# Index-query projection: merged high/low moving operand over a full PSUM bank, with the two halves added on evacuation

A Trainium2 kernel in raw Bass, reviewed for correctness before it was run.

## The reference

~~~python
import jax, jax.numpy as jnp
from jax import lax
import numpy as np
D_MODEL = 2048
BATCH = 1
SEQ = 256
DEPTH = 1
N_META = 16
EPS = 1e-6
HG_HEADS = 8
HG_KDIM = 128
HG_VDIM = 128
HG_WIDTH_K = HG_HEADS * HG_KDIM
HG_WIDTH_V = HG_HEADS * HG_VDIM
HG_CHUNK = 64
AT_HEADS = 8
AT_HDIM = 128
AT_WIDTH = AT_HEADS * AT_HDIM
IDX_HEADS = 16
IDX_HDIM = 64
IDX_TOPK_MAX = 256
Q_BLOCK = 128
D_FF = 5632
CONV_W = 3
IN_SIZES = (HG_WIDTH_K, HG_WIDTH_K, HG_WIDTH_V, HG_WIDTH_V,
            AT_WIDTH, AT_WIDTH, AT_WIDTH,
            IDX_HEADS * IDX_HDIM, IDX_HDIM, IDX_HEADS,
            D_MODEL, D_MODEL)
D_IN = sum(IN_SIZES)
kernel_name = "hgrn2_dsa_gated_hybrid_block"
def rmsnorm(x, w):
    xf = x.astype(jnp.float32)
    y = xf * lax.rsqrt(jnp.mean(xf * xf, axis=-1, keepdims=True) + EPS)
    return (y * w.astype(jnp.float32)).astype(x.dtype)
def split_cols(z, sizes):
    offs = []
    acc = 0
    for s in sizes[:-1]:
        acc += s
        offs.append(acc)
    return jnp.split(z, offs, axis=-1)
def hgrn2_mix(q_raw, f_raw, i_raw, g_raw, lb, norm_w):
    B, T, _ = q_raw.shape
    f32 = jnp.float32
    H, dk, dv, C = HG_HEADS, HG_KDIM, HG_VDIM, HG_CHUNK
    q = jax.nn.silu(q_raw.astype(f32))
    z = f_raw.astype(f32)
    lbf = lb.astype(f32)
    lf = jnp.log(lbf + (1.0 - lbf) * jax.nn.sigmoid(z))
    kc = (1.0 - lbf) * jax.nn.sigmoid(-z)
    v = i_raw.astype(f32)
    pad = (-N_META) % C
    Tp = T + pad
    N = Tp // C
    def to_chunks(a, d):
        a = jnp.pad(a, ((0, 0), (pad, 0), (0, 0)))
        return a.reshape(B, N, C, H, d).transpose(1, 0, 3, 2, 4)
    mask = jnp.tril(jnp.ones((C, C), dtype=bool))
    def step(S, inp):
        qc, kcc, vc, lfc = inp
        b = jnp.cumsum(lfc, axis=2)
        o_inter = jnp.einsum('bhtd,bhde->bhte', qc * jnp.exp(b), S)
        diff = b[:, :, :, None, :] - b[:, :, None, :, :]
        decay = jnp.exp(jnp.where(mask[None, None, :, :, None], diff, -jnp.inf))
        A = jnp.einsum('bhtd,bhtsd,bhsd->bhts', qc, decay, kcc)
        o = o_inter + jnp.einsum('bhts,bhse->bhte', A, vc)
        b_last = b[:, :, -1:, :]
        S = jnp.exp(b_last[:, :, 0, :])[..., None] * S + jnp.einsum(
            'bhsd,bhse->bhde', kcc * jnp.exp(b_last - b), vc)
        return S, o
    S0 = jnp.zeros((B, H, dk, dv), f32)
    _, o = lax.scan(step, S0, (to_chunks(q, dk), to_chunks(kc, dk),
                               to_chunks(v, dv), to_chunks(lf, dk)))
    o = o.transpose(1, 0, 3, 2, 4).reshape(B, Tp, H, dv)[:, pad:]
    o = rmsnorm(o, norm_w) * jax.nn.silu(g_raw.astype(f32).reshape(B, T, H, dv))
    return o.reshape(B, T, H * dv).astype(q_raw.dtype)
def causal_dwconv(u, w, b):
    Cn = u.shape[-1]
    y = lax.conv_general_dilated(u, w[:, None, :].astype(u.dtype), window_strides=(1,),
                                 padding=[(CONV_W - 1, 0)],
                                 dimension_numbers=('NWC', 'WIO', 'NWC'),
                                 feature_group_count=Cn)
    return y + b.astype(u.dtype)
def dsa_mix(q, k, v, qi, ki, wi, topk):
    B, T, _ = q.shape
    f32 = jnp.float32
    q = q.reshape(B, T, AT_HEADS, AT_HDIM)
    k = k.reshape(B, T, AT_HEADS, AT_HDIM)
    v = v.reshape(B, T, AT_HEADS, AT_HDIM)
    qi = qi.reshape(B, T, IDX_HEADS, IDX_HDIM)
    wi = wi * (IDX_HEADS ** -0.5)
    nb = -(-T // Q_BLOCK)
    Tq = nb * Q_BLOCK
    def blocks(a):
        a = jnp.pad(a, [(0, 0), (0, Tq - T)] + [(0, 0)] * (a.ndim - 2))
        return a.reshape((B, nb, Q_BLOCK) + a.shape[2:]).swapaxes(0, 1)
    key_pos = jnp.arange(T)
    gather = jax.vmap(lambda a, i: a[i])
    def block(inp):
        bi, qb, qib, wib = inp
        qpos = bi * Q_BLOCK + jnp.arange(Q_BLOCK)
        causal = key_pos[None, :] <= qpos[:, None]
        s_idx = jnp.einsum('bqhd,bsd->bqhs', qib, ki) * (IDX_HDIM ** -0.5)
        score = jnp.einsum('bqh,bqhs->bqs', wib, jax.nn.relu(s_idx)).astype(f32)
        score = jnp.where(causal[None], score, -jnp.inf)
        _, sel = lax.top_k(score, topk)
        valid = sel <= qpos[None, :, None]
        k_sel = gather(k, sel)
        v_sel = gather(v, sel)
        logits = jnp.einsum('bqhd,bqkhd->bqhk', qb, k_sel).astype(f32) * (AT_HDIM ** -0.5)
        logits = jnp.where(valid[:, :, None, :], logits, -jnp.inf)
        p = jax.nn.softmax(logits, axis=-1).astype(v.dtype)
        return jnp.einsum('bqhk,bqkhd->bqhd', p, v_sel)
    out = lax.map(block, (jnp.arange(nb), blocks(q), blocks(qi), blocks(wi)))
    return out.swapaxes(0, 1).reshape(B, Tq, AT_WIDTH)[:, :T]
def setup_inputs(seed: int = 0) -> dict:
    key = jax.random.key(seed)
    ks = jax.random.split(key, 20)
    nrm = jax.random.normal
    f32 = jnp.float32
    def gain(k, shape):
        return 1.0 + 0.02 * nrm(k, shape, f32)
    return {
        "x": nrm(ks[0], (BATCH, SEQ, D_MODEL), f32),
        "meta_tokens": nrm(ks[1], (N_META, D_MODEL), f32),
        "attn_norm_w": gain(ks[2], (DEPTH, D_MODEL)),
        "w_in": nrm(ks[3], (DEPTH, D_MODEL, D_IN), f32) * D_MODEL ** -0.5,
        "hgrn_lb_logits": 0.5 * nrm(ks[4], (DEPTH + 1, HG_WIDTH_K), f32),
        "hgrn_norm_w": gain(ks[5], (DEPTH, HG_VDIM)),
        "idx_k_norm_w": gain(ks[6], (DEPTH, IDX_HDIM)),
        "w_branch_hgrn": nrm(ks[7], (DEPTH, HG_WIDTH_V, D_MODEL), f32) * HG_WIDTH_V ** -0.5,
        "w_branch_dsa": nrm(ks[8], (DEPTH, AT_WIDTH, D_MODEL), f32) * AT_WIDTH ** -0.5,
        "w_out": nrm(ks[9], (DEPTH, D_MODEL, D_MODEL), f32) * D_MODEL ** -0.5,
        "ffn_norm_w": gain(ks[10], (DEPTH, D_MODEL)),
        "w_ffn_gate": nrm(ks[11], (DEPTH, D_MODEL, D_FF), f32) * D_MODEL ** -0.5,
        "w_ffn_up": nrm(ks[12], (DEPTH, D_MODEL, D_FF), f32) * D_MODEL ** -0.5,
        "ffn_conv_w": nrm(ks[13], (DEPTH, CONV_W, D_FF), f32) * CONV_W ** -0.5,
        "ffn_conv_b": 0.01 * nrm(ks[14], (DEPTH, D_FF), f32),
        "w_ffn_down": nrm(ks[15], (DEPTH, D_FF, D_MODEL), f32) * D_FF ** -0.5,
        "final_norm_w": gain(ks[16], (D_MODEL,)),
    }
def reference(x, meta_tokens, attn_norm_w, w_in, hgrn_lb_logits, hgrn_norm_w, idx_k_norm_w,
              w_branch_hgrn, w_branch_dsa, w_out, ffn_norm_w, w_ffn_gate, w_ffn_up,
              ffn_conv_w, ffn_conv_b, w_ffn_down, final_norm_w):
    B, L, _ = x.shape
    topk = min(IDX_TOPK_MAX, L // 4)
    meta = jnp.broadcast_to(meta_tokens.astype(x.dtype)[None], (B, N_META, D_MODEL))
    h = jnp.concatenate([meta, x], axis=1)
    lbs = jnp.cumsum(jax.nn.softmax(hgrn_lb_logits.astype(jnp.float32), axis=0), axis=0)
    for l in range(DEPTH):
        u = rmsnorm(h, attn_norm_w[l])
        z = u @ w_in[l]
        hq, hf, hi, hg, aq, ak, av, iq, ik, iw, ga, gb = split_cols(z, IN_SIZES)
        y_h = hgrn2_mix(hq, hf, hi, hg, lbs[l], hgrn_norm_w[l])
        y_a = dsa_mix(aq, ak, av, iq, rmsnorm(ik, idx_k_norm_w[l]), iw, topk)
        m = (jax.nn.sigmoid(ga) * (y_h @ w_branch_hgrn[l])
             + jax.nn.sigmoid(gb) * (y_a @ w_branch_dsa[l]))
        h = h + m @ w_out[l]
        u = rmsnorm(h, ffn_norm_w[l])
        a = causal_dwconv(u @ w_ffn_gate[l], ffn_conv_w[l], ffn_conv_b[l])
        h = h + (jax.nn.silu(a) * (u @ w_ffn_up[l])) @ w_ffn_down[l]
    return rmsnorm(h, final_norm_w)[:, N_META:]
_drawn_inputs = setup_inputs
def setup_inputs(seed=0):
    import zlib
    import numpy as np
    out = dict(_drawn_inputs(seed))
    spreads = {}
    factors = {'attn_norm_w': 2.87,
     'hgrn_lb_logits': 2.773,
     'hgrn_norm_w': 6.902,
     'idx_k_norm_w': 3.861,
     'ffn_norm_w': 3.937,
     'ffn_conv_b': 28.5,
     'final_norm_w': 8.42}
    for name, (base, spread) in spreads.items():
        noise = np.random.default_rng([zlib.crc32(name.encode()), seed]).standard_normal(out[name].shape)
        drawn = base * np.exp(spread * noise) if base else spread * noise
        out[name] = __import__('jax').numpy.asarray(drawn.astype(out[name].dtype))
    for name, factor in factors.items():
        out[name] = (out[name] * factor).astype(out[name].dtype)
    return out
~~~

## The kernel before

This version passed the check below.

Parts that the change does not touch are left out, as marked.

~~~python
from contextlib import ExitStack
import concourse.bass as bass
from concourse import mybir
F32 = mybir.dt.float32
F32R = mybir.dt.float32r
ACT = mybir.ActivationFunctionType
ALU = mybir.AluOpType
AX = mybir.AxisListType
ds = bass.ds
P = 128
D = 2048
KT = D // P
META, SEQ = 16, 256
T = META + SEQ
T0 = META - 2
TQ = T - T0
HEADS = 8
FF = 5632
FT = FF // P
FH = FT // 2
CH = 16
IDXH = 16
TOPK = 64
EPS = 1e-6
SCALE = float(P) ** -0.5
BIG = 2.0 ** 100
FUTURE = -2.0 ** 126
TAKEN = -2.0 ** 127
KEYS = 64 + IDXH
EARLY = 7
U_KI = 0
U_IQ = U_KI + 2
U_QFI = U_IQ + 8
U_GATE = U_QFI + 24
U_ATT = U_GATE + 32
U_G = U_ATT + 24
U_MERGE = U_G + 8
U_OUT = U_MERGE + 16
U_FF = U_OUT + 16
U_DOWN = U_FF + 2 * FH
U_FF2 = U_DOWN + FH
U_DOWN2 = U_FF2 + 2 * FH
U_END = U_DOWN2 + FH
C_HQ, C_HG, C_AQ, C_IQ, C_IK, C_IW, C_GA, C_GB = 0, 3072, 4096, 7168, 8192, 8256, 8272, 10320
V_ATTN, V_FFN, V_LB0, V_LB1, V_HGN, V_IDXK, V_CB = 0, 16, 32, 40, 48, 49, 50
V_A = 94
V_C0, V_C1, V_B = 0, 44, 88
V_C2, V_C = 0, 44
LEVELS = 8
TURN_AT = (21, 22, 23, 24, 25, 27, 28, 29)
OUTPUT_AT = (22, 23, 24, 25, 27, 28, 29, 30)
END = META + P
ZB = HEADS * T * 4
class Steps:
    def __init__(self, sem):
        self.sem, self.base, self.per, self.i, self.j = sem, 0, 0, None, 0
    def enter(self, i, per):
        self.base, self.i, self.per, self.j = self.base + self.j, i, per, 0
    def leave(self, times):
        assert self.j == self.per, (self.j, self.per)
        self.base, self.i, self.j = self.base + self.per * times, None, 0
    def value(self):
        return self.base + self.j if self.i is None else self.i * self.per + (self.base + self.j)
    def link(self, eng, ins):
        ins.then_inc(self.sem, 1)
        self.j += 1
        eng.wait_ge(self.sem, self.value())
def hybrid_block(nc, x, meta_tokens, attn_norm_w, w_in, hgrn_lb_logits, hgrn_norm_w, idx_k_norm_w,
                 w_branch_hgrn, w_branch_dsa, w_out, ffn_norm_w, w_ffn_gate, w_ffn_up,
                 ffn_conv_w, ffn_conv_b, w_ffn_down, final_norm_w, out):
    ctx = ExitStack()
    with ctx:
        SLAB = 212832
        ctx.enter_context(nc.sbuf_tensor("slab", [P, SLAB // 4], F32))
        ORIGIN = 16512
        def at(name, offset, shape, dt=F32):
            size = 4
            for n in shape[1:]:
                size *= n
            assert offset + size <= SLAB, (name, offset + size)
            return nc.alloc_sbuf_tensor_at(name, shape, dt, offset=ORIGIN + offset, align_bytes=8)
        raw = [at(f"raw{i}", 16384 * i, [P, KT, 256]) for i in range(2)]
        raw_b = [t[:].rearrange("p (b k) c -> p b k c", b=2) for t in raw]
        raw_d = [t[:].rearrange("p (a g) c -> p a (g c)", a=4) for t in raw]
        w_hi = [at(f"w_hi{i}", 32768 + 8192 * i, [P, KT, P], F32R) for i in range(4)]
        w_lo = [at(f"w_lo{i}", 65536 + 8192 * i, [P, KT, P], F32R) for i in range(4)]
        down_hi, down_lo = ([t[:].rearrange("p (a g) c -> p a (g c)", a=4) for t in w] for w in (w_hi, w_lo))
        UA = 98304
        u_hi = at("u_hi", UA, [P, KT, T], F32R)
        u_lo = at("u_lo", UA + 17408, [P, KT, T], F32R)
        u2_hi = at("u2_hi", UA, [P, KT, TQ], F32R)
        u2_lo = at("u2_lo", UA + 17408, [P, KT, TQ], F32R)
        R = [133120 + ZB * j for j in range(9)]
        m_hi = at("m_hi", R[0], [P, KT, TQ], F32R)
        m_lo = at("m_lo", R[0] + 16512, [P, KT, TQ], F32R)
        BIAS = R[8] + 64
        STG = R[8] + 2304
        CON = STG + 4112
        x_tok = [at(f"x_tok{i}", R[0] + 8192 * i, [P, D]) for i in range(3)]
        junk = at("junk", R[0] + 24576, [P, D])
        junk2 = at("junk2", R[0] + 32768, [P, D])
        vec_rows = at("vec_rows", R[7], [P, 3, P])
        diag = at("diag", R[4] + 6144, [P, 3 * P])
        u_meta = at("u_meta", R[4] + 7680, [P, KT, META])
        x_rs = at("x_rs", R[7] + 7680, [P, T])
        z_qf = at("z_qf", R[0], [P, 2 * HEADS, T])
        z_q, z_k = z_qf[:, 0:HEADS, :], z_qf[:, HEADS:2 * HEADS, :]
        z_v = at("z_v", R[2], [P, HEADS, T])
        logs = at("logs", R[4], [P, HEADS, T])
        k_sig = at("k_sig", R[3], [P, HEADS, T])
        sig = at("sig", R[5], [P, HEADS, T])
        iq = at("iq", R[6], [P, 8, TQ])
        k_raw = at("k_raw", R[5], [P, T])
        k_sq = at("k_sq", R[5] + 1088, [P, T])
        k_rs = at("k_rs", R[5] + 2176, [P, T])
        iw_raw = at("iw_raw", R[5] + 3264, [P, TQ])
        relu = [[at(f"relu{a}{t}", R[7] + 1088 * (2 * a + t), [P, T]) for t in range(2)] for a in range(2)]
        score = [at(f"score{t}", R[7] + 4352 + 1088 * t, [P, T]) for t in range(2)]
        top8 = at("top8", R[7] + 6528, [P, 8])
        ki = at("ki", R[7] + 6592, [P, T])
        xs = [at(f"xs{a}", R[5 + a], [P, 2, HEADS, P]) for a in range(2)]
        xq_all = at("xq_all", R[5], [P, HEADS, SEQ])
        k_meta = at("k_meta", R[5] + 8192, [P, HEADS, CH])
        intra_meta = at("intra_meta", R[6], [P, 2, TQ])
        intra = [at(f"intra{g}", (R[7], R[3])[g], [P, 4, 3, P]) for g in range(2)]
        v_tok = [at(f"v_tok{a}", R[4] + 1024 * a, [P, 2, P]) for a in range(2)]
        v_meta = at("v_meta", R[4] + 2048, [P, 2, P])
        masks = at("masks", STG, [P, 7, P])
        anti = at("anti", STG + 3584, [P, P])
        z_att = at("z_att", R[4], [P, 24, T])
        iq_st = [at(f"iq_st{a}", STG + 1024 * a, [P, SEQ]) for a in range(2)]
        gate_st = [at(f"gate_st{a}", R[3] + 6144 + 1032 * a, [P, TQ]) for a in range(2)]
        qkv_st = at("qkv_st", STG, [P, 3, T])
        probs = at("probs", R[7], [P, 2, T])
        v_keys = at("v_keys", R[7] + 2176, [P, 3, P])
        p_rows = at("p_rows", R[7] + 3712, [P, CH + TQ + END])
        p_last, p_first = p_rows[:, 0:CH], p_rows[:, CH:CH + TQ]
        p_next = p_rows[:, CH + TQ:CH + TQ + END]
        probs2 = at("probs2", R[7] + 6792, [2, CH])
        stat = at("stat", R[7] + 6880, [P, 12])
        ya_hi = at("ya_hi", R[4], [P, HEADS, TQ], F32R)
        ya_lo = at("ya_lo", R[5], [P, HEADS, TQ], F32R)
        z_g = at("z_g", R[3], [P, HEADS, TQ])
        o_sq = at("o_sq", R[0], [P, HEADS, TQ])
        o_rs = at("o_rs", R[1], [P, HEADS, TQ])
        yh_hi = at("yh_hi", UA, [P, HEADS, TQ], F32R)
        yh_lo = at("yh_lo", UA + 8704, [P, HEADS, TQ], F32R)
        gates = [at(f"gates{a}", R[6] + 2064 * a, [P, 2, TQ]) for a in range(4)]
        HRES = R[0] + 2 * FH * SEQ * 4
        h_res = at("h_res", HRES, [P, KT, TQ])
        x_sh = [at(f"x_sh{a}", (BIAS, R[4])[a], [P, 4, SEQ]) for a in range(2)]
        xt = [at(f"xt{a}", BIAS + 4096 + 1024 * a, [P, SEQ]) for a in range(2)]
        xm_sh = at("xm_sh", R[7] + 5184, [P, KT, 32])
        xm = at("xm", R[4] + 4096, [P, KT, 32])
        h_sh = [at(f"h_sh{a}", R[4] + 6144 + 1024 * a, [P, SEQ]) for a in range(4)]
# ... lines 156 to 181 left out
        ps = [ctx.enter_context(nc.psum_tensor(f"ps{i}", [P, 512], F32)) for i in range(8)]
        gate_spill = nc.dram_tensor("gate_spill", (P, 2 * KT, TQ), F32).ap()
        h_spill = nc.dram_tensor("h_spill", (SEQ, D), F32).ap()
        def sem(name):
            return ctx.enter_context(nc.semaphore(name))
# ... lines 187 to 333 left out
        N_PANELS = U_END // 2
# ... lines 335 to 423 left out
        def _(pool):
# ... lines 425 to 436 left out
            pool.tensor_tensor(w_lo[0][:, 8:KT, 0:KEYS], raw[0][:, 8:KT, 0:KEYS], w_hi[0][:, 8:KT, 0:KEYS].bitcast(F32),
                               ALU.subtract).then_inc(lo_ready, 2)
            for j in range(2):
                pool.wait_ge(z_free, U_IQ + j + 3)
                pool.tensor_copy(iq_st[j][:], iq[:, j, 2:TQ]).then_inc(iq_staged, 1)
            pool.wait_ge(z_free, U_QFI + 2)
            with pool.Fori(1, 4) as i:
                for j in range(2):
# ... lines 445 to 453 left out
            for t in range(2):
                pool.wait_ge(chosen, t + 1)
                w = END + P * t
                pool.affine_select(out=bias[:, t, 0:w], in_=bias[:, t, 0:w], compare_op=ALU.is_ge, fill=-BIG,
                                   base=META + P * t, pattern=[[-1, w]], channel_multiplier=1)\
                    .then_inc(bias_ready, 1)
            def keep_where(tile, pattern, base, cm, last=False):
                ins = pool.affine_select(out=tile, in_=tile, compare_op=ALU.is_ge, fill=0.0, base=base,
                                         pattern=pattern, channel_multiplier=cm)
# ... lines 463 to 483 left out
            def stage_head(h):
                for n, t0 in enumerate((T0, 0, 0)):
                    pool.tensor_copy(qkv_st[:, n, t0:T], z_att[:, ds(h + 8 * n, 1), t0:T].rearrange("p a t -> p (a t)"))\
                        .then_inc(qkv_staged, 1)
            pool.wait_ge(z_free, U_ATT + 17 - 32 + 2)
            for b in range(2):
                pool.wait_ge(spilled[b], 16 * 16)
            steps.link(pool, pool.memset(v_keys[:, 2, :], 0.0))
            steps.link(pool, pool.memset(p_rows[:], 0.0))
            stage_head(0)
            pool.wait_ge(z_free, U_G - 32 + 2)
            with pool.Fori(1, 8) as h:
                pool.wait_ge(logits, h)
# ... lines 497 to 517 left out
            def x_quad(q):
                for a in range(4):
                    for k in range(4):
                        pool.dma_start(x_sh[q % 2][32 * a:32 * a + 32, k, :].rearrange("j (b i) -> j b i", i=32),
                                       x_blocks[a, :, 4 * q + k, :, :]).then_inc(x_sh_in[q % 2], 16)
            def squares(n, tile, last=False):
                pool.wait_ge(out_free, n + 3)
                src = h_res[:, tile, :].rearrange("p a t -> p (a t)")
# ... lines 526 to 532 left out
            steps.link(pool, pool.memset(ssq[:], 0.0))
            pool.wait_ge(projected, U_MERGE)
            pool.wait_ge(ya_ready, 9)
            pool.memset(xm_sh[:], 0.0).then_inc(xm_zeroed, 1)
            x_quad(0)
            pool.wait_ge(xm_zeroed, 1)
            for a in range(4):
                pool.dma_start(xm_sh[32 * a:32 * a + 2, :, :], meta_blocks[a, T0:META, :, :]).then_inc(xm_in, 16)
            pool.wait_ge(projected, U_OUT)
            x_quad(1)
            for n in range(16):
# ... lines 544 to 558 left out
        def _(pe):
            mm = nc.tensor.matmul
            def products(acc, s, ks, mov_hi, mov_lo, wk=None, first=0, last=KT - 1):
                for k in ks:
                    mm(acc, w_hi[s][:, k, :], mov_hi(k), start=(k == first), stop=False)
                    mm(acc, w_hi[s][:, k, :], mov_lo(k), start=False, stop=False)
                    ins = mm(acc, w_lo[s][:, k, :], mov_hi(k), start=False, stop=(k == last))
                return ins
            def tokens(t0, hi=u_hi, lo=u_lo, end=T):
                return lambda k: hi[:, k, t0:end], lambda k: lo[:, k, t0:end]
            def project(n, s, bank, t0, parts=((0, KT),), between=()):
                pe.wait_ge(lo_ready, n + 1)
                for q, (a, b) in enumerate(parts):
                    ins = products(ps[bank][:, 0:T - t0], s, range(a, b), *tokens(t0))
                    if q == len(parts) - 1:
                        ins.then_inc(projected, 1)
                    if q < len(between):
                        between[q]()
# ... lines 577 to 614 left out
            def keys_low(k):
                return mm(keys_acc, w_lo[0][:, k, 0:KEYS], u_hi[:, k, :], start=False, stop=(k == KT - 1))
            for k in range(EARLY, EARLY + 4):
                turn_rest(k)
            warm_up(2)
            pe.wait_ge(key_hi, 1)
            for k in range(8):
                keys_high(k)
                if k + 11 < KT:
                    turn_rest(k + 11)
                if k == 1:
                    pe.wait_ge(key_lo, 1)
                    keys_low(0)
                if k >= 1:
                    keys_low(k)
            pe.wait_ge(hi_ready, 2)
            for k in range(8, KT):
                keys_high(k)
            pe.wait_ge(lo_ready, 2)
            for k in range(8, KT):
                ins = keys_low(k)
            ins.then_inc(projected, 2)
            def turn_vectors():
                pe.wait_ge(vec_in, 16 * 10)
                for n, rows in enumerate((V_A, V_B, V_C)):
                    ins = nc.tensor.transpose(ps[4 + n][:, 0:rows], vec_rows[0:rows, n, :], ident[0:rows, 0:rows])
                ins.then_inc(vec_turned, 1)
            def spread_roots():
                pe.wait_ge(x_diag, 3)
                mm(ps[2][:, 0:T], ones[:], diag[:, P - META:3 * P], start=True, stop=True).then_inc(x_spread, 1)
            def key_squares():
                pe.wait_ge(key_sq, 1)
                pe.wait_ge(vec_ready, 3)
                mm(ps[2][:, 0:T], ones[0:64, :], k_sq[0:64, :], start=True, stop=True)
                mm(ps[3][64:P, 0:T], ident[0:64, 0:64], k_raw[0:64, :], start=True, stop=True)
                for t in range(2):
                    ins = nc.tensor.transpose(ps[6][:, IDXH * t:IDXH * t + IDXH],
                                              k_raw[64:KEYS, META + P * t:META + P * t + P], ident[64:KEYS, 64:KEYS])
                ins.then_inc(key_sum, 1)
            pe.wait_ge(hi_half, 1)
            for k in range(8):
                mm(ps[0][:, 0:TQ], w_hi[2][:, k, :], u_hi[:, k, T0:T], start=(k == 0), stop=False)
                mm(ps[0][:, 0:TQ], w_hi[2][:, k, :], u_lo[:, k, T0:T], start=False, stop=False)
            pe.wait_ge(lo_half, 1)
            for k in range(8):
                mm(ps[0][:, 0:TQ], w_lo[2][:, k, :], u_hi[:, k, T0:T], start=False, stop=False)
            pe.wait_ge(lo_ready, 3)
            products(ps[0][:, 0:TQ], 2, range(8, KT), *tokens(T0)).then_inc(projected, 1)
            project(3, 3, 1, T0, ((0, 3), (3, 10), (10, KT)), (spread_roots, turn_vectors))
            pe.wait_ge(z_free, 5)
            project(4, 0, 0, T0, ((0, 8), (8, KT)), (key_squares,))
            for n in range(5, 10):
                pe.wait_ge(z_free, n + 1)
                project(n, n % 4, n % 2, T0)
            pe.wait_ge(key_ready, 2)
            def query_forget(i, t0):
                for u in range(4):
                    if u % 2 == 0:
                        pe.wait_ge(iq_staged, 2 * i + (u // 2 + 1))
                        pe.wait_ge(relu_done, 8 * i + (2 * u + 4))
                        for t in range(2):
                            for b in range(2):
                                half = slice(64 * b, 64 * b + 64)
                                ins = mm(ps[2 + 2 * b + t][:, 0:END + P * t], iq_st[u // 2][half, P * t:P * t + P],
                                         ki[half, 0:END + P * t],
                                         start=True, stop=True)
                                if t == 1:
                                    ins.then_inc(scored, 1)
                    n = U_QFI + u
                    pe.wait_ge(z_free, 4 * i + (n + 1))
                    project(4 * i + n, n % 4, n % 2, t0)
            with pe.Fori(0, 2) as i:
                query_forget(i, T0)
            with pe.Fori(2, 4) as i:
                query_forget(i, 0)
            with pe.Fori(0, 2) as i:
                for u in range(4):
                    n = U_QFI + 16 + u
                    pe.wait_ge(z_free, 4 * i + (n + 1))
                    project(4 * i + n, n % 4, n % 2, 0)
            def grams(level):
                pe.wait_ge(x_made, 3 * level + 3)
                if level >= 2:
                    pe.wait_ge(gram_taken, 2 * level - 2)
                for h in range(HEADS):
                    ins = mm(ps[2 + 2 * (level % 2) + h // 4][:, P * (h % 4):P * (h % 4) + P],
                             xs[level % 2][:, 0, h, :], xs[level % 2][:, 1, h, :], start=True, stop=True)
                ins.then_inc(gram_done, 1)
            def diagonal(g):
                pe.wait_ge(diag_taken, 2 * g)
                for a in range(2):
                    for j in range(4):
                        cols = slice(META + P * a, META + P * a + P)
# ... lines 708 to 732 left out
            def turn_v(h):
                pe.wait_ge(*((hv_copied, h - 1) if h >= 2 else (meta_taken, 4)))
                bank = ps[6 + h % 2]
                for a in range(2):
# ... lines 737 to 746 left out
            def outputs(h):
# ... lines 748 to 751 left out
                mm(o[:, 2 + P:TQ], v_tok[h % 2][:, 1, :], part[:, h % 4, 1, :], start=False, stop=True,
                   skip_group_check=True).then_inc(o_made, 1)
            def gate_jobs(u):
                jobs = []
# ... lines 756 to 776 left out
            for u in range(32):
                if u < 2:
                    pe.wait_ge(z_free, U_GATE + u + 1)
                pe.wait_ge(gates_free, u + 1)
                with_jobs(U_GATE + u, T0, gate_jobs(u))
            def o_squares(h):
                pe.wait_ge(o_sq_ready, h + 1)
                if h >= 2:
                    pe.wait_ge(o_std, h - 1)
                mm(ps[2 + h % 2][:, 0:TQ], ones[:], o_sq[:, h, :], start=True, stop=True).then_inc(o_sum, 1)
            def head_logits(h):
                pe.wait_ge(qkv_staged, 3 * (h + 1))
# ... lines 789 to 794 left out
                mm(ps[4][0:2, T:T + CH], qkv_st[:, 0, T0:META], qkv_st[:, 1, 0:CH],
                   start=True, stop=True).then_inc(logits, 1)
            def attention_jobs(u):
                if u == 23:
                    return [(6, lambda: head_logits(0))]
                return [(8, lambda: o_squares(u // 3))] if u % 3 == 1 else []
            for u in range(24):
                n = U_ATT + u
                if u < 2:
                    pe.wait_ge(gates_free, 32 + u + 1)
                pe.wait_ge(z_free, n - 32 + 1)
                with_jobs(n, T0 if u < 8 else 0, attention_jobs(u))
            for i in range(2):
                for u in range(4):
# ... lines 809 to 817 left out
                    def values(i=i, u=u):
# ... lines 819 to 824 left out
                        mm(ps[2][:, TQ - CH:TQ], v_keys[:, 2, :], p_last, start=False, stop=True,
                           skip_group_check=True).then_inc(pv_done, 1)
                    n = U_G + u
                    pe.wait_ge(z_free, 4 * i + (n - 32 + 1))
                    project(4 * i + n, n % 4, n % 2, T0, ((0, 13), (13, KT)), (turn_p, values))
                    if 4 * i + u < HEADS - 1:
# ... lines 831 to 838 left out
            def hgrn_part(n, u):
                for k in range(8):
                    if n == U_MERGE:
                        pe.wait_ge(yh_ready, k + 1)
                    ins = products(ps[2 * (u % 2) + 1][:, 0:TQ], n % 4, (k,), lambda k: yh_hi[:, k, :],
                                   lambda k: yh_lo[:, k, :], last=7)
                ins.then_inc(projected, 1)
            pe.wait_ge(z_free, U_MERGE - 32 + 1)
            pe.wait_ge(ya_ready, 8)
            pe.wait_ge(lo_ready, U_MERGE + 1)
            attention_part(U_MERGE, 0)
            pe.wait_ge(lo_ready, U_MERGE + 2)
            attention_part(U_MERGE + 1, 1)
            pe.wait_ge(z_free, U_MERGE - 32 + 2)
            hgrn_part(U_MERGE, 0)
            hgrn_part(U_MERGE + 1, 1)
            for n in (U_MERGE + 2, U_MERGE + 3):
                pe.wait_ge(lo_ready, n + 1)
                pe.wait_ge(merge_free, n - U_MERGE + 1)
                attention_part(n, n - U_MERGE)
                hgrn_part(n, n - U_MERGE)
            with pe.Fori(0, 3) as i:
                for u in range(4):
                    n = U_MERGE + 4 + u
                    pe.wait_ge(lo_ready, 4 * i + (n + 1))
                    pe.wait_ge(merge_free, 4 * i + (u + 5))
                    attention_part(n, u)
                    hgrn_part(n, u)
            pe.wait_ge(m_ready, 14)
            with pe.Fori(0, 4) as i:
                for u in range(4):
                    n = U_OUT + u
                    pe.wait_ge(out_free, 4 * i + (u + 1))
                    pe.wait_ge(lo_ready, 4 * i + (n + 1))
                    for k in range(KT):
                        if u == 0 and k >= 14:
                            pe.wait_ge(m_ready, k + 1)
                        ins = products(ps[6 + u % 2][:, 0:TQ], n % 4, (k,), lambda k: m_hi[:, k, :],
                                       lambda k: m_lo[:, k, :])
                    ins.then_inc(projected, 1)
            for half, (u_ff, u_down) in enumerate(((U_FF, U_DOWN), (U_FF2, U_DOWN2))):
                def gate_up(u, ks, half=half, u_ff=u_ff):
                    t0, cols = (0, TQ) if u < 2 else (2, SEQ)
                    ins = products(ps[4 * half + u][:, 0:cols], (u_ff + u) % 4, ks, *tokens(t0, u2_hi, u2_lo, TQ))
                    if ks[-1] == KT - 1:
                        ins.then_inc(projected, 1)
                if half == 0:
                    pe.wait_ge(lo_ready, u_ff + 1)
                    pe.wait_ge(u2l_ready, 15)
                    gate_up(0, range(8))
                    pe.wait_ge(ssq_ready, 1)
                    mm(ps[4][:, 0:TQ], ones[:], ssq[:], start=True, stop=False)
                    pe.wait_ge(ssq_ready, 2)
                    mm(ps[4][:, 0:TQ], ones[:], h_sq[:], start=False, stop=True).then_inc(ssq_sum, 1)
                    gate_up(0, range(8, 15))
                    pe.wait_ge(u2l_ready, 16)
                    gate_up(0, (15,))
                    for u in range(1, 4):
                        pe.wait_ge(lo_ready, u_ff + u + 1)
                        gate_up(u, range(KT))
                else:
# ... lines 900 to 937 left out
        def _(act):
# ... lines 939 to 1062 left out
            def take_o(h):
                act.wait_ge(o_made, h + 1)
                activation(z_v[:, h, T0:T], ps[2 + h % 4][:, 0:TQ], ACT.Copy).then_inc(o_out, 1)
            act.wait_ge(forget_ready, HEADS)
            for u in range(32):
# ... lines 1068 to 1084 left out
                if u == 19:
                    act.wait_ge(meta_done, 1)
                    for g in range(2):
                        activation(intra_meta[:, g, 2:TQ], ps[2 + g][:, 0:SEQ], ACT.Copy).then_inc(meta_taken, 1)
                if u == 20:
                    act.wait_ge(pm_done, 1)
# ... lines 1091 to 1099 left out
                if u >= 2:
                    act.wait_ge(spilled[b], 16 * (u // 2))
                act.wait_ge(projected, n + 1)
                activation(gate_st[b][:], ps[n % 2][:, 0:TQ], ACT.Copy).then_inc(gates_free, 1)
                act.wait_ge(gates_free, u + 3)
                act.dma_start(gate_spill[:, u, :], gate_st[b][:]).then_inc(spilled[b], 16)
            for u in range(24):
                h = u // 3
                ahead(U_ATT + u)
                if u % 3 == 0:
                    act.wait_ge(o_out, h + 1)
                    activation(o_sq[:, h, :], z_v[:, h, T0:T], ACT.Square).then_inc(o_sq_ready, 1)
                if u % 3 == 2:
                    act.wait_ge(o_sum, h + 1)
# ... lines 1114 to 1137 left out
            loop(U_G, 4, 2, head_unit)
            act.wait_ge(z_free, U_MERGE - 32 + 2)
            for h in range(HEADS + 1):
                if h < HEADS:
                    activation(z_g[:, h, :], z_g[:, h, :], ACT.Silu).then_inc(g_ready, 1)
                if h:
                    act.wait_ge(o_gated, h)
                    activation(yh_hi[:, h - 1, :], z_v[:, h - 1, T0:T], ACT.Copy).then_inc(yh_hi_ready, 1)
            def gate_sigmoid(n):
                act.wait_ge(gate_scaled, n + 1)
# ... lines 1148 to 1213 left out
        def _(dve):
# ... lines 1215 to 1217 left out
            def rest(n, m):
                dve.wait_ge(hi_ready, n + 1)
                v.tensor_tensor(w_lo[m % 4][:], raw[(m // 2) % 2][:, :, P * (m % 2):P * (m % 2) + P],
                                w_hi[m % 4][:].bitcast(F32), ALU.subtract).then_inc(lo_ready, 1)
            def ahead(n, m):
                if isinstance(n, int) and n + 3 >= U_END:
                    return
                rest(n + 3, m + 3)
            v.memset(rstat[:], 1.0).then_inc(z_free, 2)
            v.memset(x_tok[0][0:P - META, :], 0.0).then_inc(meta_zeroed, 1)
            v.memset(lb[:], 0.0).then_inc(ff_taken, 4)
# ... lines 1229 to 1237 left out
                                vec_a[:, V_ATTN + 4 * b:V_ATTN + 4 * b + 4].rearrange("p (k t) -> p k t", t=1)
                                .to_broadcast([P, 4, META]), ALU.mult).then_inc(meta_weighted, 1)
            def rest_x(n):
                k, part, toks = x_part(n)
                dve.wait_ge(uh_ready, n)
                v.scalar_tensor_tensor(u_lo[:, k, toks], part, vec_a[:, V_ATTN + k:V_ATTN + k + 1],
                                       u_hi[:, k, toks].bitcast(F32), ALU.mult, ALU.subtract).then_inc(ul_ready, 1)
            for n in range(1, EARLY + 1):
                rest_x(n)
            dve.wait_ge(meta_rounded, 1)
            v.tensor_tensor(u_lo[:, :, 0:META], u_meta[:], u_hi[:, :, 0:META].bitcast(F32), ALU.subtract)
            for n in range(EARLY + 1, KT + EARLY + 1):
                if n == EARLY + 5:
                    dve.wait_ge(key_hi, 1)
                    v.tensor_tensor(w_lo[0][:, 0:8, 0:KEYS], raw[0][:, 0:8, 0:KEYS], w_hi[0][:, 0:8, 0:KEYS].bitcast(F32),
                                    ALU.subtract).then_inc(key_lo, 1)
                rest_x(n)
            dve.wait_ge(hi_half, 1)
            v.tensor_tensor(w_lo[2][:, 0:8, :], raw[1][:, 0:8, 0:P], w_hi[2][:, 0:8, :].bitcast(F32),
                            ALU.subtract).then_inc(lo_half, 1)
            v.scalar_tensor_tensor(junk2[:], x_tok[2][:], 1.0, x_tok[2][:], ALU.mult, ALU.mult,
                                   accum_out=rstat[:, 2:3]).then_inc(x_sum, 1)
            dve.wait_ge(lo_ready, 2)
            dve.wait_ge(hi_ready, 3)
            v.tensor_tensor(w_lo[2][:, 8:KT, :], raw[1][:, 8:KT, 0:P], w_hi[2][:, 8:KT, :].bitcast(F32),
                            ALU.subtract).then_inc(lo_ready, 1)
            rest(3, 3)
            dve.wait_ge(x_std, 1)
            v.reciprocal(rstat[:, 0:3], rstat[:, 3:6]).then_inc(x_rstd, 1)
            dve.wait_ge(x_rstd, 1)
            for t in range(3):
                v.tensor_scalar(diag[:, P * t:P * t + P], ident[:], rstat[:, t:t + 1], None, ALU.mult).then_inc(x_diag, 1)
            dve.wait_ge(x_spread, 1)
            v.tensor_copy(x_rs[:], ps[2][:, 0:T]).then_inc(x_rs_ready, 1)
            dve.wait_ge(x_rs_ready, 1)
            dve.wait_ge(projected, 2)
            v.tensor_tensor(k_raw[0:KEYS, :], ps[7][0:KEYS, 0:T], x_rs[0:KEYS, :], ALU.mult).then_inc(z_free, 2)
            def take_iq(n):
                dve.wait_ge(projected, n + 1)
                v.tensor_tensor(iq[:, n - U_IQ, :], ps[n % 2][:, 0:TQ], x_rs[:, T0:T], ALU.mult).then_inc(z_free, 1)
            take_iq(2)
            rest(4, 4)
            dve.wait_ge(vec_turned, 1)
            v.tensor_copy(vec_a[:, KT:], ps[4][:, KT:V_A]).then_inc(vec_ready, 1)
            v.tensor_copy(vec_b[:], ps[5][:, 0:V_B]).then_inc(vec_ready, 1)
            v.tensor_copy(vec_c[:], ps[6][:, 0:V_C]).then_inc(vec_ready, 1)
            dve.wait_ge(vec_ready, 3)
            link(v.tensor_tensor(lb[:, 0, :], vec_a[:, V_LB0:V_LB0 + 8], vec_a[:, V_LB1:V_LB1 + 8], ALU.max))
            v.tensor_tensor(lb[:, 1, :], vec_a[:, V_LB0:V_LB0 + 8], lb[:, 0, :], ALU.subtract)
            v.tensor_tensor(lb[:, 2, :], vec_a[:, V_LB1:V_LB1 + 8], lb[:, 0, :], ALU.subtract).then_inc(lb_diff, 1)
            dve.wait_ge(lb_exp, 1)
            link(v.tensor_tensor(lb[:, 0, :], lb[:, 1, :], lb[:, 2, :], ALU.add))
            link(v.reciprocal(lb[:, 0, :], lb[:, 0, :]))
            v.tensor_tensor(lb[:, 3, :], lb[:, 2, :], lb[:, 0, :], ALU.mult)
            link(v.tensor_tensor(lb[:, 1, :], lb[:, 1, :], lb[:, 0, :], ALU.mult))
            ahead(2, 2)
            take_iq(3)
            dve.wait_ge(key_std, 1)
            v.tensor_scalar(iw_tok[:].rearrange("p a b -> p (a b)"), ps[6][:, 0:2 * IDXH],
                            (IDXH ** -0.5) * (64 ** -0.5), None, ALU.mult).then_inc(key_ready, 1)
            link(v.reciprocal(k_rs[:], k_rs[:]))
            v.scalar_tensor_tensor(ki[0:64, :], k_raw[0:64, :], vec_a[0:64, V_IDXK:V_IDXK + 1], k_rs[0:64, :],
                                   ALU.mult, ALU.mult)
            v.scalar_tensor_tensor(ki[64:P, :], ps[3][64:P, 0:T], vec_a[64:P, V_IDXK:V_IDXK + 1], k_rs[64:P, :],
                                   ALU.mult, ALU.mult).then_inc(key_ready, 1)
            v.memset(score[0][:], 0.0)
            v.memset(score[1][:], 0.0).then_inc(score_added, 2)
            for n in range(3, 9):
                ahead(n, n)
                take_iq(n + 1)
            ahead(9, 9)
            dve.wait_ge(key_ready, 2)
            def add_score(i, t0):
                for u in range(4):
                    m = U_QFI + u
                    dve.wait_ge(relu_done, 8 * i + (2 * u + 2 + 4))
                    dve.wait_ge(score_added, 4 * i + (u + 2))
                    for t in range(2):
                        w = END + P * t
# ... lines 1317 to 1319 left out
                    ahead(4 * i + m, m)
                    dve.wait_ge(projected, 4 * i + (m + 1))
                    v.tensor_tensor(z_qf[:, ds(4 * i + u, 1), t0:T].rearrange("p a t -> p (a t)"),
                                    ps[m % 2][:, 0:T - t0], x_rs[:, t0:T], ALU.mult).then_inc(z_free, 1)
            with dve.Fori(0, 2) as i:
                add_score(i, T0)
# ... lines 1326 to 1332 left out
            for u in range(8):
# ... lines 1334 to 1336 left out
                if u < 4:
                    top_keys(u // 2, 4)
                    if u % 2:
                        t = u // 2
                        w = END + P * t
                        link(v.tensor_scalar(bias[:, t, 0:w], score[t][:, 0:w], TAKEN, BIG, ALU.is_equal, ALU.mult))
                        v.tensor_scalar(bias[:, t, 0:w], bias[:, t, 0:w], -BIG, None, ALU.add).then_inc(chosen, 1)
                if u in (4, 5):
                    dve.wait_ge(sig_ready, 2)
# ... lines 1346 to 1349 left out
                ahead(m, m)
                dve.wait_ge(projected, m + 1)
                v.tensor_tensor(z_v[:, u, 0:END], ps[m % 2][:, 0:END], x_rs[:, 0:END], ALU.mult)
                v.tensor_tensor(z_v[:, u, T - 1:END - 1:-1], ps[m % 2][:, END:T], x_rs[:, END:T], ALU.mult)\
                    .then_inc(z_free, 1)
            def halves(tile, m):
                return tile.rearrange("p h (n two m) -> p h n two m", two=2, m=m)
# ... lines 1357 to 1383 left out
            def sum_up(level):
# ... lines 1385 to 1387 left out
                v.tensor_tensor(c[:, :, :, 1, :], c[:, :, :, 1, :],
                                c[:, :, :, 0, m - 1:m].to_broadcast([P, HEADS, n, m]), ALU.add).then_inc(summed, 1)
            def take_level(level):
                m = 1 << level
# ... lines 1392 to 1394 left out
                for g in range(2):
                    dve.wait_ge(gram_taken, 2 * level - 1 + g) if level else dve.wait_ge(intra_zeroed, 2)
                    v.copy_predicated(halves(intra[g][:, :, 0:2, :].rearrange("p h a t -> p h (a t)"), m)[:, :, :, 1, :],
                                      masks[:, level:level + 1, :].bitcast(mybir.dt.int32)
# ... lines 1399 to 1456 left out
            for u in range(24):
# ... lines 1458 to 1460 left out
                if u == 23:
# ... lines 1462 to 1466 left out
                    mask_logits(0)
                dve.wait_ge(projected, m + 1)
                v.tensor_tensor(z_att[:, u, t0:T], ps[m % 2][:, 0:T - t0], x_rs[:, t0:T], ALU.mult).then_inc(z_free, 1)
                if u % 3 == 2:
                    dve.wait_ge(o_std, h + 1)
# ... lines 1472 to 1474 left out
            for h in range(HEADS):
# ... lines 1476 to 1484 left out
                ahead(m, m)
                dve.wait_ge(projected, m + 1)
                v.tensor_tensor(z_g[:, h, :], ps[m % 2][:, 0:TQ], x_rs[:, T0:T], ALU.mult).then_inc(z_free, 1)
                dve.wait_ge(ya_hi_ready, h + 1)
                v.tensor_tensor(ya_lo[:, h, :], ps[2][:, 0:TQ], ya_hi[:, h, :].bitcast(F32), ALU.subtract)\
# ... lines 1490 to 1500 left out
            for n in range(16):
                m, g, bank = U_MERGE + n, gates[n % 4], 2 * (n % 2)
                dve.wait_ge(projected, m + 1)
                dve.wait_ge(gate_sig, n + 1)
                v.tensor_tensor(g[:, 0, :], ps[bank + 1][:, 0:TQ], g[:, 0, :], ALU.mult)
# ... lines 1506 to 1610 left out
_INS = ['x', 'meta_tokens', 'attn_norm_w', 'w_in', 'hgrn_lb_logits', 'hgrn_norm_w', 'idx_k_norm_w',
        'w_branch_hgrn', 'w_branch_dsa', 'w_out', 'ffn_norm_w', 'w_ffn_gate', 'w_ffn_up',
        'ffn_conv_w', 'ffn_conv_b', 'w_ffn_down', 'final_norm_w']
def kernel(**inputs):
# ... lines 1615 to 1619 left out
    for name in _INS:
        a = np.ascontiguousarray(inputs[name])
        arrays[f"in_{name}_dram"] = a
        args.append(nc.dram_tensor(f"in_{name}_dram", a.shape, mybir.dt.from_np(a.dtype), kind="ExternalInput").ap())
    args.append(nc.dram_tensor("out_0_dram", (1, SEQ, D), F32, kind="ExternalOutput").ap())
# ... lines 1625 to 1628 left out
~~~

## The change

The eight index-query units form three split-precision products per contraction tile. The change places `u_hi` and `u_lo` in one tensor `u_all`, so one 512-column matmul against `w_hi` makes the high-high product in the left half of a bank and the high-low product in the right half, and a 256-column matmul adds the `w_lo` term on the left. The two tokens before `META` are dropped, since the index queries never use them. The vector engine scales both halves by `x_rs` and adds them through a small buffer `iq_sum`.

~~~diff
--- before.py
+++ after.py
@@ -85,10 +85,10 @@
         w_hi = [at(f"w_hi{i}", 32768 + 8192 * i, [P, KT, P], F32R) for i in range(4)]
         w_lo = [at(f"w_lo{i}", 65536 + 8192 * i, [P, KT, P], F32R) for i in range(4)]
         down_hi, down_lo = ([t[:].rearrange("p (a g) c -> p a (g c)", a=4) for t in w] for w in (w_hi, w_lo))
         UA = 98304
-        u_hi = at("u_hi", UA, [P, KT, T], F32R)
-        u_lo = at("u_lo", UA + 17408, [P, KT, T], F32R)
+        u_all = at("u_all", UA, [P, 2, KT, T], F32R)
+        u_hi, u_lo = u_all[:, 0, :, :], u_all[:, 1, :, :]
         u2_hi = at("u2_hi", UA, [P, KT, TQ], F32R)
         u2_lo = at("u2_lo", UA + 17408, [P, KT, TQ], F32R)
         R = [133120 + ZB * j for j in range(9)]
         m_hi = at("m_hi", R[0], [P, KT, TQ], F32R)
@@ -112,9 +112,9 @@
         iq = at("iq", R[6], [P, 8, TQ])
         k_raw = at("k_raw", R[5], [P, T])
         k_sq = at("k_sq", R[5] + 1088, [P, T])
         k_rs = at("k_rs", R[5] + 2176, [P, T])
-        iw_raw = at("iw_raw", R[5] + 3264, [P, TQ])
+        iq_sum = at("iq_sum", R[5] + 3264, [P, SEQ])
         relu = [[at(f"relu{a}{t}", R[7] + 1088 * (2 * a + t), [P, T]) for t in range(2)] for a in range(2)]
         score = [at(f"score{t}", R[7] + 4352 + 1088 * t, [P, T]) for t in range(2)]
         top8 = at("top8", R[7] + 6528, [P, 8])
         ki = at("ki", R[7] + 6592, [P, T])
@@ -650,23 +650,43 @@
                 for t in range(2):
                     ins = nc.tensor.transpose(ps[6][:, IDXH * t:IDXH * t + IDXH],
                                               k_raw[64:KEYS, META + P * t:META + P * t + P], ident[64:KEYS, 64:KEYS])
                 ins.then_inc(key_sum, 1)
+            def query_high(n, k):
+                return mm(ps[n % 2][:].rearrange("p (a t) -> p a t", a=2), w_hi[n % 4][:, k, :], u_all[:, :, k, META:T],
+                          start=(k == 0), stop=(k == KT - 1), skip_group_check=True)
+            def query_low(n, k):
+                mm(ps[n % 2][:, 0:SEQ], w_lo[n % 4][:, k, :], u_hi[:, k, META:T], start=False, stop=False,
+                   skip_group_check=True)
+            def queries(n, between=()):
+                pe.wait_ge(lo_ready, n + 1)
+                for k in range(KT):
+                    if k == KT - 1:
+                        query_low(n, k)
+                        query_high(n, k).then_inc(projected, 1)
+                    else:
+                        query_high(n, k)
+                        query_low(n, k)
+                    for at_k, job in between:
+                        if k == at_k - 1:
+                            job()
             pe.wait_ge(hi_half, 1)
             for k in range(8):
-                mm(ps[0][:, 0:TQ], w_hi[2][:, k, :], u_hi[:, k, T0:T], start=(k == 0), stop=False)
-                mm(ps[0][:, 0:TQ], w_hi[2][:, k, :], u_lo[:, k, T0:T], start=False, stop=False)
+                query_high(2, k)
             pe.wait_ge(lo_half, 1)
             for k in range(8):
-                mm(ps[0][:, 0:TQ], w_lo[2][:, k, :], u_hi[:, k, T0:T], start=False, stop=False)
+                query_low(2, k)
             pe.wait_ge(lo_ready, 3)
-            products(ps[0][:, 0:TQ], 2, range(8, KT), *tokens(T0)).then_inc(projected, 1)
-            project(3, 3, 1, T0, ((0, 3), (3, 10), (10, KT)), (spread_roots, turn_vectors))
+            for k in range(8, KT):
+                query_low(2, k)
+                ins = query_high(2, k)
+            ins.then_inc(projected, 1)
+            queries(3, ((3, spread_roots), (10, turn_vectors)))
             pe.wait_ge(z_free, 5)
-            project(4, 0, 0, T0, ((0, 8), (8, KT)), (key_squares,))
+            queries(4, ((8, key_squares),))
             for n in range(5, 10):
                 pe.wait_ge(z_free, n + 1)
-                project(n, n % 4, n % 2, T0)
+                queries(n)
             pe.wait_ge(key_ready, 2)
             def query_forget(i, t0):
                 for u in range(4):
                     if u % 2 == 0:
@@ -1273,9 +1293,11 @@
             dve.wait_ge(projected, 2)
             v.tensor_tensor(k_raw[0:KEYS, :], ps[7][0:KEYS, 0:T], x_rs[0:KEYS, :], ALU.mult).then_inc(z_free, 2)
             def take_iq(n):
                 dve.wait_ge(projected, n + 1)
-                v.tensor_tensor(iq[:, n - U_IQ, :], ps[n % 2][:, 0:TQ], x_rs[:, T0:T], ALU.mult).then_inc(z_free, 1)
+                v.tensor_tensor(iq_sum[:], ps[n % 2][:, 0:SEQ], x_rs[:, META:T], ALU.mult)
+                link(v.tensor_tensor(iq[:, n - U_IQ, 2:TQ], ps[n % 2][:, SEQ:2 * SEQ], x_rs[:, META:T], ALU.mult))
+                v.tensor_tensor(iq[:, n - U_IQ, 2:TQ], iq[:, n - U_IQ, 2:TQ], iq_sum[:], ALU.add).then_inc(z_free, 1)
             take_iq(2)
             rest(4, 4)
             dve.wait_ge(vec_turned, 1)
             v.tensor_copy(vec_a[:, KT:], ps[4][:, KT:V_A]).then_inc(vec_ready, 1)
~~~

## The check

The check is the build for the chip, then a run in the instruction-level simulator with its race detector on. The run must end, and the outputs must be finite and agree with the reference within bounds. The ways it can end:

A. it passes
B. a data race: two accesses to the same memory (SBUF, PSUM or DRAM) that nothing orders, a PSUM bank conflict among them
C. a semaphore race: a wait that different increments can meet, or an increment or clear that is not ordered with a wait and can change what the wait sees
D. deadlock or hang: instructions wait on each other for ever, whether the build finds the cycle, the simulator stops, or the run times out
E. NaN or inf turns up in an output or on the way
F. wrong values: finite, but they differ from the reference by more than the check allows
G. a read of memory that was never written or still holds another tile's data, or an access out of bounds
H. the build refuses the kernel: no space, an operand or instruction that the hardware rules do not allow, or a check of the builder such as low-precision accumulation
I. the chip stops the program with an error

## The review, before the run

**iq_sum, the place that deserves the least trust.** `take_iq` writes `iq_sum`, then writes `iq` under `link(...)`, then reads both. The wait in `link` covers the second instruction and, through in-order completion, the first. The kernel already relies on this with `lb[:, 1, :]` and `lb[:, 2, :]` under one `lb_diff`. Both reads after writes are therefore ordered.

The reverse hazard is the next `take_iq` overwriting `iq_sum` after the previous final add has read it. For units 2 and 3, later `link` calls force completion. For units 4 to 9 only one `rest` instruction lies between. `projected >= n + 1` does not prove that the previous add finished, because unit n waits only for `z_free >= n + 1`, which is `take_iq(n - 2)`. The order rests on one in-order vector queue, where the earlier instruction reads before the later one writes. That should be accepted, but no semaphore closes it.

**iq_sum placement.** It covers R[5]+3264 to R[5]+4288, just after `k_rs`. `diag` ends at R[4]+7680 and `u_meta` at R[5], and `junk2` ends at R[4]+6144. `sig` reuses the region only after forget units whose `z_free` values follow all the query units. The replaced `iw_raw` has no visible user; the index weights come from `k_raw[64:KEYS]` through `ps[6]`.

**Layout.** `u_all` takes 2·16·272·4 = 34816 bytes, from 98304 to 133120 = R[0]. Its second half starts at +17408, the old `u_lo` address. `u_hi` and `u_lo` become access patterns, which the file already slices and bitcasts elsewhere. The moving operand is [128, 2, 256] with an outer step of 4352 elements. The output is [128, 2, 256], exactly 512 fp32, or one bank.

**Accumulation bits.** The only `start=True` is `query_high(n, 0)`, which writes all 512 columns. Each `query_low` then adds to columns 0:256, whose bits are set. As the Trainium skill's PSUM page states, start clears the whole bank's bits, so a narrower later matmul with no second start is sound. Every k has one high and one low. In unit 2, highs 0–7 precede lows 0–7, then k = 8–15 run as pairs. Both paths end on `query_high` with stop set over the full bank.

**Bank reuse.** Columns 258:512 of `ps[0]` and `ps[1]` are newly touched. The transposed x is read from PSUM only while `u_hi` and `u_lo` are made. The key products consume the whole of `u_hi`/`u_lo` before unit 2 starts. Unit 4 waits for `z_free >= 5`: 2 + 2 + `take_iq(2)`. Units 5–9 wait for n + 1, which `take_iq(n - 2)` reaches. `z_free` still rises once per unit, on the last instruction, after both PSUM reads. Unit 10 waits for 11, which is `take_iq(8)`.

**Counts and jobs.** `projected` still rises once per unit. The jobs run after k = 2, 9 and 7, matching the old parts (0,3), (3,10) and (0,8). `spread_roots`, `turn_vectors` and `key_squares` use banks 2 to 6, so they do not disturb the open group. The waits on `hi_half`, `lo_half` and `lo_ready` are unchanged, so no cycle is added. `link` counts at build time and later loops take its new base.

**Indices.** `iq[:, j, 2:TQ]` holds tokens 16 to 271, matching `META:T`. The visible Pool copy reads exactly `2:TQ`, so the unwritten columns 0:2 are not read. `iq_st` is 256 wide, so the hidden loop copies should match.

**Operand rules.** Each PSUM-reading vector instruction has one PSUM and one SBUF input, as the Trainium skill's PSUM page requires. All operands start at partition 0.

**Numerics.** The same three terms are summed in fp32 in another order. Only a top-64 tie near 1e-6 relative could flip, which is unlikely.

Chances: A 85, B 6, C 1, D 1, E 1, F 2, G 1, H 3, I 0.

Forecast: A.

## The result

The version failed with a data race.

~~~text
RaceCondition: Single-core race (core 0)
WRITE(iq_sum_82) without proper synchronization with prior op READ(iq_sum_82) which is DVE instruction #73, but this WRITE is only synchronized with DVE instructions through #72.
Prior Instruction I-9526 : DVE TensorTensor wait:S[dve_step]>=8 out=[dt.float32@iq_78_set+518:[[2064, 128], [1, 256]]] in=[dt.float32@iq_78_set+518:[[2064, 128], [1, 256]], dt.float32@iq_sum_82_set:[[256, 128], [1, 256]]] op=AluOpType.add  update:S[z_free]++1
Current Instruction I-9530 : DVE TensorTensor wait:S[projected]>=6 out=[dt.float32@iq_sum_82_set:[[256, 128], [1, 256]]] in=[dt.float32@ps1_set:[[512, 128], [1, 256]], dt.float32@x_rs_72_set+16:[[272, 128], [1, 256]]] op=AluOpType.mult 
~~~

## The repair

A later version passed the same check. Against the failing version:

~~~diff
--- before.py
+++ after.py
@@ -1288,18 +1288,20 @@
             for t in range(3):
                 v.tensor_scalar(diag[:, P * t:P * t + P], ident[:], rstat[:, t:t + 1], None, ALU.mult).then_inc(x_diag, 1)
             dve.wait_ge(x_spread, 1)
             v.tensor_copy(x_rs[:], ps[2][:, 0:T]).then_inc(x_rs_ready, 1)
             dve.wait_ge(x_rs_ready, 1)
             dve.wait_ge(projected, 2)
             v.tensor_tensor(k_raw[0:KEYS, :], ps[7][0:KEYS, 0:T], x_rs[0:KEYS, :], ALU.mult).then_inc(z_free, 2)
             def take_iq(n):
                 dve.wait_ge(projected, n + 1)
+                if n > U_IQ:
+                    dve.wait_ge(z_free, n + 2)
                 v.tensor_tensor(iq_sum[:], ps[n % 2][:, 0:SEQ], x_rs[:, META:T], ALU.mult)
                 link(v.tensor_tensor(iq[:, n - U_IQ, 2:TQ], ps[n % 2][:, SEQ:2 * SEQ], x_rs[:, META:T], ALU.mult))
                 v.tensor_tensor(iq[:, n - U_IQ, 2:TQ], iq[:, n - U_IQ, 2:TQ], iq_sum[:], ALU.add).then_inc(z_free, 1)
             take_iq(2)
             rest(4, 4)
             dve.wait_ge(vec_turned, 1)
             v.tensor_copy(vec_a[:, KT:], ps[4][:, KT:V_A]).then_inc(vec_ready, 1)
             v.tensor_copy(vec_b[:], ps[5][:, 0:V_B]).then_inc(vec_ready, 1)
             v.tensor_copy(vec_c[:], ps[6][:, 0:V_C]).then_inc(vec_ready, 1)
~~~

## Why

**The lines.** The new `take_iq` sends every unit through one scratch tile, `iq_sum`. It writes the tile with `v.tensor_tensor(iq_sum[:], ps[n % 2][:, 0:SEQ], x_rs[:, META:T], ALU.mult)`. It reads it two instructions later in the add that ends `.then_inc(z_free, 1)`. Before the change each unit was a single instruction that wrote its own slice of `iq`, so no SBUF scratch tile was reused from unit to unit.

**The two instructions in the message.** The prior one touches `iq` at element 518. A row of `iq` has `TQ` = 258 elements, so 518 = 2·258 + 2. That is `iq[:, 2, 2:TQ]`, and with `U_IQ` = 2 it is the final add of `take_iq(4)`.

Its wait `dve_step>=8` agrees with the printed `link` calls. There is one in `take_iq(2)`, four in the `lb` block, one in `take_iq(3)`, one on `k_rs`, and the eighth in `take_iq(4)`.

The current instruction waits for `projected>=6` and reads `ps1`, so it is the first product of `take_iq(5)`.

**What the vector engine had waited for.** The `link` in `take_iq(4)` proves completion up to the linked product, which stands directly before the add. This fits "only synchronized with DVE instructions through #72" with the add as #73. The add raises `z_free`, but the vector engine does not wait on that before its next write of `iq_sum`.

Two other waits lie in between, and neither covers the add.
- `ahead(4, 4)` waits on `hi_ready` and issues one subtraction. Its `lo_ready` increment is not waited for before the write.
- `projected >= 6` means that unit 5 is done. The tensor engine entered unit 5 after `z_free >= 6`. The count is 2 from the `rstat` memset, 2 from `k_raw`, and 1 each from `take_iq(2)` and `take_iq(3)`. It therefore proves the add of `take_iq(3)`, one unit too early.

The write of `take_iq(5)` thus has no completed-read proof against the add of `take_iq(4)`. The checker does not take queue order as one.

**Why the earlier units did not trip it.** After `take_iq(2)` come the linked `lb` instructions, and after `take_iq(3)` comes `link(v.reciprocal(k_rs[:], k_rs[:]))`. Each waits on an instruction issued after the add. From `take_iq(4)` on, only `rest` stands between units. By the code the pairs 5→6 to 8→9 have the same gap, but the failing run reports only the first.

**The repair.** After `take_iq(n - 1)` the value of `z_free` is 4 + (n − 2) = n + 2. The line `dve.wait_ge(z_free, n + 2)` therefore waits for exactly the add that last read `iq_sum`. It is a real ordering edge on the reader's completion, so it cures the race rather than hiding it.

The guard `if n > U_IQ` only skips the first unit, which has no earlier reader. The wait is redundant for units 3 and 4, which later links already order. It cannot close a cycle, because the increment comes from an earlier instruction on the same queue.

**What has nothing to do with it.** `u_all`, `query_high`, `query_low`, `queries`, the full-bank accumulation, the placement of `iq_sum` and the `link` inside `take_iq` are unchanged in the version that passed.

**Not settled.** No run shows whether the race would have changed any value.

## On a chip

Harm looks unlikely here, but nothing shown ran this on a chip. The Trainium skill's page "VectorE: DVE Perf Modes" says that the pipeline flush is no data fence and that an unheld instruction may start early. The measurements it gives there concern reads after writes, where one intervening Vector instruction removed the stale reads; here a 2048-element `rest` subtraction stands between the read and the overwrite, so by inference the read is long over.

## The review in hindsight

The review found the cause and chose another letter. It named `iq_sum` as the place of least trust and worked out that `projected >= n + 1` reaches back only to `take_iq(n - 2)`. It also saw that only a `rest` lies between the later units.

The step that went wrong is "The order rests on one in-order vector queue, where the earlier instruction reads before the later one writes. That should be accepted, but no semaphore closes it." That queue order counts as synchronisation was assumed, and B got 6.

The printed code shows its vector program waiting on its own increments in several places rather than trusting queue order. `link` makes the engine wait on its own increment, as does `dve.wait_ge(x_rs_ready, 1)` directly after the copy that raises it, and `add_score` waits on `score_added`. Those guard writes before later accesses. The overwrite of a scratch tile is the same kind of dependence in the other direction, and the check includes a race detector. With no wait found for the add of `take_iq(4)`, the forecast should have been B.

## What to carry to other kernels

When a change adds a scratch tile that successive units reuse, look for the wait that proves the last reader finished before the next write, even when both sit on one engine. This race detector did not accept queue order on the vector engine for a write after a read. Count how far back a wait that passes through another engine reaches: with two alternating banks it proved the unit before last, not the last. Check every pair of units, because unrelated waits can cover the first few and leave the steady run bare.
